# Intra-block GLA scores computed per 32-key strip: column-tiled matmuls, folded masks and a compact diagonal buffer

A Trainium2 kernel in Tile, reviewed for correctness before it was run.

## The reference

~~~python
import jax, jax.numpy as jnp
from jax import lax
import numpy as np
D_MODEL = 2048
BATCH = 1
SEQ = 256
DEPTH = 1
MEM_LEN = 256
EPS = 1e-6
GLA_HEADS = 4
GLA_DK = 128
GLA_DV = 256
GLA_WIDTH = GLA_HEADS * GLA_DV
GLA_KWIDTH = GLA_HEADS * GLA_DK
GLA_CHUNK = 64
GK_RANK = 16
GK_NORMALIZER = 16.0
FOX_HEADS = 8
FOX_DH = 64
FOX_WIDTH = FOX_HEADS * FOX_DH
FOX_BLOCK = 128
FORGET_BIAS_INIT = 3.0
MEM_HEADS = 4
MEM_DH = 128
MEM_WIDTH = MEM_HEADS * MEM_DH
N_BRANCH = 3
MIX_WIDTH = GLA_WIDTH + FOX_WIDTH + MEM_WIDTH
IN_SIZES = (
    GLA_KWIDTH, GLA_KWIDTH, GLA_WIDTH, GLA_WIDTH, GK_RANK,
    FOX_WIDTH, FOX_WIDTH, FOX_WIDTH, FOX_HEADS, FOX_WIDTH,
    MEM_WIDTH, MEM_WIDTH,
    N_BRANCH * D_MODEL,
)
IN_COLS = int(sum(IN_SIZES))
IN_OFFSETS = tuple(int(v) for v in np.cumsum(IN_SIZES)[:-1])
BRANCH_ROWS = (0, GLA_WIDTH, GLA_WIDTH + FOX_WIDTH, MIX_WIDTH)
kernel_name = "hybrid_gla_fox_mem_gated_merge"
def rmsnorm(x, gain):
    xf = x.astype(jnp.float32)
    out = xf * lax.rsqrt(jnp.mean(xf * xf, axis=-1, keepdims=True) + EPS)
    return (out * gain.astype(jnp.float32)).astype(x.dtype)
def gla_chunked(q, k, v, g):
    B, S, H, DK = q.shape
    DV = v.shape[-1]
    C = GLA_CHUNK
    N = S // C
    def to_chunks(t):
        return t.astype(jnp.float32).reshape(B, N, C, H, -1).transpose(1, 0, 3, 2, 4)
    qc, kc, vc, gc = to_chunks(q * (DK ** -0.5)), to_chunks(k), to_chunks(v), to_chunks(g)
    causal = jnp.tril(jnp.ones((C, C), dtype=bool))
    def step(state, inp):
        qi, ki, vi, gi = inp
        b = jnp.cumsum(gi, axis=2)
        o_inter = jnp.einsum('bhcd,bhde->bhce', qi * jnp.exp(b), state)
        diff = b[:, :, :, None, :] - b[:, :, None, :, :]
        decay = jnp.exp(jnp.where(causal[None, None, :, :, None], diff, -jnp.inf))
        scores = jnp.einsum('bhid,bhjd,bhijd->bhij', qi, ki, decay)
        o_intra = jnp.einsum('bhij,bhje->bhie', scores, vi)
        b_last = b[:, :, -1:, :]
        k_dec = ki * jnp.exp(b_last - b)
        state = state * jnp.exp(b_last[:, :, 0, :, None]) + jnp.einsum('bhcd,bhce->bhde', k_dec, vi)
        return state, o_inter + o_intra
    state0 = jnp.zeros((B, H, DK, DV), jnp.float32)
    _, outs = lax.scan(step, state0, (qc, kc, vc, gc))
    return outs.transpose(1, 0, 3, 2, 4).reshape(B, S, H, DV)
def forgetting_attention(q, k, v, log_f):
    B, S, H, Dh = q.shape
    nb = S // FOX_BLOCK
    c = jnp.cumsum(log_f, axis=1).transpose(0, 2, 1)
    kh = k.transpose(0, 2, 1, 3)
    vh = v.transpose(0, 2, 1, 3)
    q_blocks = q.transpose(0, 2, 1, 3).reshape(B, H, nb, FOX_BLOCK, Dh).transpose(2, 0, 1, 3, 4)
    cq_blocks = c.reshape(B, H, nb, FOX_BLOCK).transpose(2, 0, 1, 3)
    key_pos = jnp.arange(S)
    scale = Dh ** -0.5
    def block(args):
        qb, cqb, idx = args
        s = jnp.einsum('bhqd,bhkd->bhqk', qb, kh).astype(jnp.float32) * scale
        s = s + cqb[..., None] - c[:, :, None, :]
        q_pos = idx * FOX_BLOCK + jnp.arange(FOX_BLOCK)
        s = jnp.where(key_pos[None, :] <= q_pos[:, None], s, -jnp.inf)
        p = jax.nn.softmax(s, axis=-1)
        return jnp.einsum('bhqk,bhkd->bhqd', p.astype(vh.dtype), vh)
    out = lax.map(block, (q_blocks, cq_blocks, jnp.arange(nb)))
    return out.transpose(1, 0, 3, 2, 4).reshape(B, S, H, Dh)
def memory_attention(q, mem_k, mem_v):
    s = jnp.einsum('bqhd,bkhd->bhqk', q, mem_k).astype(jnp.float32) * (q.shape[-1] ** -0.5)
    p = jax.nn.softmax(s, axis=-1)
    return jnp.einsum('bhqk,bkhd->bqhd', p.astype(mem_v.dtype), mem_v)
def setup_inputs(seed: int = 0) -> dict:
    key = jax.random.key(seed)
    ks = jax.random.split(key, 16)
    f32 = jnp.float32
    x = jax.random.normal(ks[0], (BATCH, SEQ, D_MODEL), f32)
    mem = jax.random.normal(ks[1], (BATCH, MEM_LEN, D_MODEL), f32)
    norm_gain = 1.0 + 0.02 * jax.random.normal(ks[2], (DEPTH, D_MODEL), f32)
    w_in = jax.random.normal(ks[3], (DEPTH, D_MODEL, IN_COLS), f32) * D_MODEL ** -0.5
    w_gk_up = jax.random.normal(ks[4], (DEPTH, GK_RANK, GLA_KWIDTH), f32) * GK_RANK ** -0.5
    b_gk = 0.1 * jax.random.normal(ks[5], (DEPTH, GLA_KWIDTH), f32)
    gla_norm_gain = 1.0 + 0.02 * jax.random.normal(ks[6], (DEPTH, GLA_DV), f32)
    b_f = FORGET_BIAS_INIT + 0.1 * jax.random.normal(ks[7], (DEPTH, FOX_HEADS), f32)
    mem_norm_gain = 1.0 + 0.02 * jax.random.normal(ks[8], (DEPTH, D_MODEL), f32)
    w_mem_kv = jax.random.normal(ks[9], (DEPTH, D_MODEL, 2 * MEM_WIDTH), f32) * D_MODEL ** -0.5
    kb = jax.random.split(ks[10], 3)
    w_branch = jnp.concatenate([
        jax.random.normal(kb[0], (DEPTH, GLA_WIDTH, D_MODEL), f32) * GLA_WIDTH ** -0.5,
        jax.random.normal(kb[1], (DEPTH, FOX_WIDTH, D_MODEL), f32) * FOX_WIDTH ** -0.5,
        jax.random.normal(kb[2], (DEPTH, MEM_WIDTH, D_MODEL), f32) * MEM_WIDTH ** -0.5,
    ], axis=1)
    w_out = jax.random.normal(ks[11], (DEPTH, D_MODEL, D_MODEL), f32) * D_MODEL ** -0.5
    final_gain = 1.0 + 0.02 * jax.random.normal(ks[12], (D_MODEL,), f32)
    return {"x": x, "mem": mem, "norm_gain": norm_gain, "w_in": w_in, "w_gk_up": w_gk_up,
            "b_gk": b_gk, "gla_norm_gain": gla_norm_gain, "b_f": b_f,
            "mem_norm_gain": mem_norm_gain, "w_mem_kv": w_mem_kv, "w_branch": w_branch,
            "w_out": w_out, "final_gain": final_gain}
def reference(x, mem, norm_gain, w_in, w_gk_up, b_gk, gla_norm_gain, b_f,
              mem_norm_gain, w_mem_kv, w_branch, w_out, final_gain):
    B, S, D = x.shape
    M = mem.shape[1]
    for l in range(DEPTH):
        h = rmsnorm(x, norm_gain[l])
        z = h @ w_in[l]
        (gq, gk_, gv, ggate, gdown, fq, fk, fv, flogit, fgate,
         mq, mgate, merge) = jnp.split(z, IN_OFFSETS, axis=-1)
        gk_log = jax.nn.log_sigmoid((gdown @ w_gk_up[l] + b_gk[l]).astype(jnp.float32)) / GK_NORMALIZER
        o_a = gla_chunked(gq.reshape(B, S, GLA_HEADS, GLA_DK), gk_.reshape(B, S, GLA_HEADS, GLA_DK),
                          gv.reshape(B, S, GLA_HEADS, GLA_DV), gk_log.reshape(B, S, GLA_HEADS, GLA_DK))
        o_a = rmsnorm(o_a, gla_norm_gain[l]).reshape(B, S, GLA_WIDTH).astype(x.dtype)
        o_a = o_a * jax.nn.silu(ggate)
        log_f = jax.nn.log_sigmoid((flogit + b_f[l]).astype(jnp.float32))
        o_b = forgetting_attention(fq.reshape(B, S, FOX_HEADS, FOX_DH), fk.reshape(B, S, FOX_HEADS, FOX_DH),
                                   fv.reshape(B, S, FOX_HEADS, FOX_DH), log_f)
        o_b = o_b.reshape(B, S, FOX_WIDTH) * jax.nn.silu(fgate)
        mkv = rmsnorm(mem, mem_norm_gain[l]) @ w_mem_kv[l]
        mk, mv = jnp.split(mkv, 2, axis=-1)
        o_c = memory_attention(mq.reshape(B, S, MEM_HEADS, MEM_DH), mk.reshape(B, M, MEM_HEADS, MEM_DH),
                               mv.reshape(B, M, MEM_HEADS, MEM_DH))
        o_c = o_c.reshape(B, S, MEM_WIDTH) * jax.nn.silu(mgate)
        gates = jax.nn.sigmoid(merge.reshape(B, S, N_BRANCH, D))
        wb = w_branch[l]
        y = (gates[:, :, 0] * (o_a @ wb[BRANCH_ROWS[0]:BRANCH_ROWS[1]])
             + gates[:, :, 1] * (o_b @ wb[BRANCH_ROWS[1]:BRANCH_ROWS[2]])
             + gates[:, :, 2] * (o_c @ wb[BRANCH_ROWS[2]:BRANCH_ROWS[3]]))
        x = x + y @ w_out[l]
    return rmsnorm(x, final_gain)
_drawn_inputs = setup_inputs
def setup_inputs(seed=0):
    import zlib
    import numpy as np
    out = dict(_drawn_inputs(seed))
    spreads = {}
    factors = {'norm_gain': 4.143,
     'b_gk': 4.278,
     'gla_norm_gain': 32.192,
     'b_f': 64.0,
     'mem_norm_gain': 8.0,
     'final_gain': 8.414}
    for name, (base, spread) in spreads.items():
        noise = np.random.default_rng([zlib.crc32(name.encode()), seed]).standard_normal(out[name].shape)
        drawn = base * np.exp(spread * noise) if base else spread * noise
        out[name] = __import__('jax').numpy.asarray(drawn.astype(out[name].dtype))
    for name, factor in factors.items():
        out[name] = (out[name] * factor).astype(out[name].dtype)
    return out
~~~

## The kernel before

This version passed the check below.

Parts that the change does not touch are left out, as marked.

~~~python
import math
from contextlib import ExitStack
import numpy as np
import concourse.bass as bass
import concourse.tile as tile
from concourse import mybir
from concourse._compat import with_exitstack
F32 = mybir.dt.float32
F32R = mybir.dt.float32r
AF = mybir.ActivationFunctionType
ALU = mybir.AluOpType
AX = mybir.AxisListType
P = 128
S = 256
NT = S // P
D = 2048
KT = D // P
NB = 512
EPS = 1e-6
OFF = {}
_o = 0
for _n, _w in (
    ("gq", 512), ("gk", 512), ("gv", 1024), ("ggate", 1024), ("gdown", 16),
    ("fq", 512), ("fk", 512), ("fv", 512), ("flogit", 8), ("fgate", 512),
    ("mq", 512), ("mgate", 512), ("merge", 3 * D),
):
    OFF[_n] = _o
    _o += _w
IN_COLS = int(_o)
ORDER = [("in", OFF["gq"]), ("in", OFF["gk"]), ("in", OFF["gv"]), ("in", OFF["gv"] + NB),
         ("in", OFF["fq"]), ("in", OFF["fk"]), ("in", OFF["fv"]),
         ("kv", 0), ("kv", NB), ("in", OFF["mq"]),
         ("in", OFF["ggate"]), ("in", OFF["ggate"] + NB), ("in", OFF["fgate"]), ("in", OFF["mgate"])]
for _n in range(4):
    ORDER += [("in", OFF["merge"] + _b * D + _n * NB) for _b in range(3)]
    ORDER.append(("br", _n * NB))
ORDER += [("out", _n * NB) for _n in range(4)]
C_GAIN, C_MGAIN, C_BGK, C_GLAG, C_BF, C_N = 0, 16, 32, 36, 38, 39
QS = 128 ** -0.5
N_WARM = 7
STEPS = (32, 8, 2)
Q_OFF = (0, 96, 160)
Q_N = 192
BR_KT = (range(0, 8), range(8, 12), range(12, 16))
@with_exitstack
def body(ctx, tc, xw, memT, xn, memn, wall, wsm, wup, cst, fgain, out):
    nc = tc.nc
    MM = nc.tensor.matmul
    cpool = ctx.enter_context(tc.tile_pool(name="cpool", bufs=1))
    wpool = ctx.enter_context(tc.tile_pool(name="wpool", bufs=4))
    hpool = ctx.enter_context(tc.tile_pool(name="hpool", bufs=1))
    apool = ctx.enter_context(tc.tile_pool(name="apool", bufs=14))
    bpool = ctx.enter_context(tc.tile_pool(name="bpool", bufs=8))
    spool = ctx.enter_context(tc.tile_pool(name="spool", bufs=2))
    ps_acc = ctx.enter_context(tc.tile_pool(name="ps_acc", bufs=4, space=bass.MemoryType.PSUM))
    ps_att = ctx.enter_context(tc.tile_pool(name="ps_att", bufs=4, space=bass.MemoryType.PSUM))
    ctx.enter_context(tc.manual_schedule())
    uid = [0]
    def nm(s):
        uid[0] += 1
        return f"{s}{uid[0]}"
    def a4(shape, dt=F32):
        return apool.tile(shape, dt, tag="a4", name=nm("a"))
    def a2(shape, dt=F32):
        return bpool.tile(shape, dt, tag="a2", name=nm("b"))
    def acc():
        return ps_acc.tile([P, NB], F32, tag="acc", name=nm("acc"))
    def att():
        return ps_att.tile([P, NB], F32, tag="att", name=nm("att"))
    class Lane(list):
        skip = 0
        def pull(self):
            if self.skip > 0:
                self.skip -= 1
                return
            while self:
                try:
                    self.skip = (next(self[0]) or 1) - 1
                    return
                except StopIteration:
                    self.pop(0)
# ... lines 82 to 90 left out
    def pull():
        post.pull()
        side.pull()
        main.pull()
    def split_w(src, hi, lo, cast=nc.scalar.copy):
        cast(hi, src)
        nc.vector.tensor_tensor(out=lo, in0=src, in1=hi.bitcast(F32), op=ALU.subtract)
    N_STREAM = len(ORDER) - 1
    raws, parts, last_w = {}, {}, {}
    done = [0, 0, 0]
    def whole(q):
        if q not in last_w:
            last_w[q] = tuple(hpool.tile([P, 4, NB], F32R, tag=f"{t}12_{q}", name=nm("last")) for t in "xm")
        return last_w[q]
    def w_load(upto):
        while done[0] <= min(upto, 4 * N_STREAM + 1):
# ... lines 107 to 109 left out
            if i:
                raws[done[0]] = wpool.tile([P, 4, NB], F32, tag="raw", name=nm("raw"), bufs=3)
                nc.sync.dma_start(raws[done[0]], wall[i - 1, :, 4 * q:4 * q + 4, :])
            done[0] += 1
    def w_cast(upto):
        while done[1] <= min(upto, 8 * N_STREAM + 3):
# ... lines 116 to 121 left out
            else:
                hi = wpool.tile([P, 2, NB], F32R, tag="hi", name=nm("hi"))
            if q < 4:
                lo = wpool.tile([P, 2, NB], F32R, tag="lo", name=nm("lo"))
                first_piece(q, s, hi, lo)
                done[2] += 1
                parts[n] = [hi, lo]
                if n == 7:
                    w_load(6)
            else:
                nc.scalar.copy(hi, raws[q][:, 2 * s:2 * s + 2, :])
                parts[n] = [hi]
    def w_sub(upto):
        while done[2] <= min(upto, 8 * N_STREAM + 3):
# ... lines 136 to 138 left out
            if n >= 8 * N_STREAM:
                lo = whole(q - 4 * N_STREAM + 2)[1][:, 2 * s:2 * s + 2, :]
            else:
                lo = wpool.tile([P, 2, NB], F32R, tag="lo", name=nm("lo"))
            nc.vector.tensor_tensor(out=lo, in0=raws[q][:, 2 * s:2 * s + 2, :], in1=parts[n][0].bitcast(F32),
                                    op=ALU.subtract)
            parts[n].append(lo)
            if s == 1:
                w_load(q + 3)
    nblk = [0]
    def w_block():
        i = nblk[0]
        nblk[0] += 1
        return i
    def w_kts(i, group=1):
        for p in range(8):
# ... lines 155 to 157 left out
            if group == 1:
                w_sub(n + 2)
            hi, lo = parts.pop(n)
            for k in range(2):
                yield 2 * p + k, hi[:, k, :], lo[:, k, :]
    def h_of(h, kt):
        return h[kt // 4][:, kt % 4]
    def natural(h, kts, wsrc):
        ps = [acc() for _ in range(NT)]
        first, last = kts[0], kts[-1]
        for kt, hi, lo in wsrc:
            hk = h_of(h, kt)
            for t in range(NT):
                h1 = hk[:, 0, t * P:(t + 1) * P]
                h2 = hk[:, 1, t * P:(t + 1) * P]
                MM(ps[t], lhsT=h1, rhs=hi, start=(kt == first), stop=False)
                MM(ps[t], lhsT=h1, rhs=lo, start=False, stop=False)
                MM(ps[t], lhsT=h2, rhs=hi, start=False, stop=(kt == last))
            pull()
        return ps
    def transposed(h, i, r, bank=acc, group=4):
        ps = [None] * 4
        held = []
        def copy(c):
            nc.scalar.copy(r[:, c, :], ps[c][:, S:])
        def add(c):
            nc.vector.tensor_tensor(out=r[:, c, :], in0=ps[c][:, :S], in1=r[:, c, :], op=ALU.add)
        for kt, hi, lo in w_kts(i, group // 2 or 1):
            held.append((kt, hi, lo))
            if len(held) < group:
                continue
            def high(c):
                if ps[c] is None:
                    ps[c] = bank()
                for kt, hi, lo in held:
                    MM(ps[c], lhsT=hi[:, c * P:(c + 1) * P], rhs=h_of(h, kt).rearrange("p a s -> p (a s)"),
                       start=(kt == 0), stop=False, skip_group_check=True)
# ... lines 195 to 228 left out
    def rsqrt(r, m4, n):
        p = spool.tile([P, n], F32, tag="nw_p", name=nm("nwp"))
        u = spool.tile([P, n], F32, tag="nw_u", name=nm("nwu"))
# ... lines 232 to 237 left out
    def rms_of(src, col, stage):
        ssq = spool.tile([P, NT, 2], F32, tag="ssq", name=nm("ssq"))
        held = []
        for wait in (5, 2):
            t = len(held) // 2
            for c in range(2):
                held.append(stage())
                nc.sync.dma_start(held[-1], src[:, t, c * 1024:(c + 1) * 1024])
            yield wait
        for i, raw in enumerate(held):
            nc.scalar.activation(raw, raw, AF.Square, accum_out=ssq[:, i // 2, i % 2:i % 2 + 1])
            yield (1, 4, 1, 1)[i]
        ms = spool.tile([P, NT], F32, tag="ms", name=nm("ms"))
        nc.vector.tensor_tensor(out=ms, in0=ssq[:, :, 0], in1=ssq[:, :, 1], op=ALU.add)
        nc.vector.tensor_scalar(ms, ms, 4.0 / D, 4 * EPS, ALU.mult, ALU.add)
        yield from rsqrt(col, ms, NT)
    def row_of(col, row, wait=2):
        dg = a2([P, NT, P])
        for t in range(NT):
            nc.vector.tensor_scalar(dg[:, t, :], ident, col[:, t:t + 1], None, ALU.mult)
        yield wait
        ps = att()
        MM(ps[:, :S], lhsT=ones, rhs=dg.rearrange("p t s -> p (t s)"), start=True, stop=True)
        yield 1
        nc.scalar.copy(row, ps[:, :S])
        yield 1
    cs = cpool.tile([P, C_N], F32, name="cs")
    nc.scalar.dma_start(cs, cst)
    warm = cpool.tile([P, 1], F32, name="warm")
    nc.gpsimd.memset(warm, 1.0)
    x12 = []
    nc.scalar.preload_act_table_set("natural_log_exp_and_others")
    ident = cpool.tile([P, P], F32, name="ident")
    ones = cpool.tile([P, P], F32, name="ones")
    nc.vector.memset(ones, 1.0)
    nc.gpsimd.affine_select(out=ident, in_=ones, pattern=[[-1, P]],
                            compare_op=ALU.is_equal, fill=0.0, base=0,
                            channel_multiplier=1)
    warm_ps = att()
    for _ in range(N_WARM):
        MM(warm_ps[:, :P], lhsT=ones, rhs=ones, start=True, stop=True)
    def high_x(h, raw, k, gc):
        nc.scalar.activation(h[:, k, 0, :], raw, AF.Copy, scale=gc)
    def low_x(h, raw, k, gc):
        nc.vector.scalar_tensor_tensor(out=h[:, k, 1, :], in0=raw, scalar=gc,
                                       in1=h[:, k, 0, :].bitcast(F32), op0=ALU.mult, op1=ALU.subtract)
    def new_h(tag, g):
        return hpool.tile([P, 4, 2, S], F32R, tag=f"{tag}{g}", name=nm(tag))
# ... lines 286 to 304 left out
    def first_piece(g, s, hi, lo):
# ... lines 306 to 308 left out
        both = hpool.tile([P, 8 * S], F32, tag=f"m12_{p % 4}", name=nm("xw"))
        both = both[:, :6 * S].rearrange("p (k c) -> p k c", k=2)
        step = 1 if g < 2 else 2
        for k in range(0, 2, step):
            ks, kts = slice(k, k + step), slice(2 * p + k, 2 * p + k + step)
            cut = (0, S, 2 * S, 3 * S) if kts.start == 0 else (0, 3 * S)
            for a, b in zip(cut, cut[1:]):
                nc.sync.dma_start(both[:, ks, a:b], xw[:, kts, a:b])
            for j in range(k, k + step):
                kt = 2 * p + j
                high_x(x12[g], both[:, j, :S], kt % 4, cs[:, C_GAIN + kt:C_GAIN + kt + 1])
                low_x(x12[g], both[:, j, :S], kt % 4, cs[:, C_GAIN + kt:C_GAIN + kt + 1])
                for a in ((0, S) if kt == 0 else (0,)):
                    sl = slice(a, S if kt == 0 and a == 0 else NB)
                    split_w(both[:, j, S + sl.start:S + sl.stop], hi[:, j, sl], lo[:, j, sl])
        if (g, s) == (2, 1):
            nc.sync.dma_start(wsr, wsm)
            nc.sync.dma_start(w3r, wup)
    zs = []
    wsr = cpool.tile([P, KT, 24], F32, name="wsr")
    w3r = a2([96, 512])
    w3 = cpool.tile([96, 512], F32R, name="w3")
    sm = cpool.tile([64, S], F32, name="sm")
    def small():
        for g in range(2):
            z0 = a4([P, 8, P], F32)
            nc.gpsimd.memset(z0, 0.0)
            ws = a4([P, 8, P], F32R)
            nc.gpsimd.tensor_copy(ws, z0)
            zs.append(ws)
        yield 15
        for g in range(2):
            ws, wr = zs[g], wsr[:, 8 * g:8 * g + 8, :]
            for (a, b, wdt) in ((0, 0, 16), (32, 16, 8)):
                nc.vector.tensor_copy(ws[:, :, a:a + wdt], wr[:, :, b:b + wdt])
                nc.vector.tensor_tensor(out=ws[:, :, 64 + a:64 + a + wdt], in0=wr[:, :, b:b + wdt],
                                        in1=ws[:, :, a:a + wdt].bitcast(F32), op=ALU.subtract)
                yield 1
        nc.scalar.copy(w3, w3r)
        nc.vector.tensor_tensor(out=w3[32:64], in0=w3r[32:64], in1=w3[32:64].bitcast(F32), op=ALU.subtract)
        yield 2
        sp = att()
        for kt in range(KT):
            MM(sp, lhsT=zs[kt // 8][:, kt % 8, :], rhs=h_of(x12, kt).rearrange("p a s -> p (a s)"),
               start=(kt == 0), stop=(kt == KT - 1))
            if kt % 4 == 3:
                yield 1
        nc.scalar.copy(sm, sp[0:64, S:])
        nc.vector.tensor_tensor(out=sm, in0=sp[0:64, :S], in1=sm, op=ALU.add)
        nc.vector.tensor_tensor(out=sm, in0=sp[64:128, :S], in1=sm, op=ALU.add)
        yield 1
    xcol = cpool.tile([P, NT], F32, name="xcol")
    xrow = cpool.tile([P, S], F32, name="xrow")
    mcol = cpool.tile([P, NT], F32, name="mcol")
    mrow = cpool.tile([P, S], F32, name="mrow")
    G = {}
    def scale_T(r, row, by=1.0):
        nc.vector.scalar_tensor_tensor(out=r, in0=r, scalar=by, in1=row.unsqueeze(1).to_broadcast([P, 4, S]),
                                       op0=ALU.mult, op1=ALU.mult)
    def proj_T(h, *then):
        r = a4([P, 4, S])
        transposed(h, w_block(), r)
        for t in then:
            post.append(t(r))
        return r
    def scaled(row, by=1.0):
        def then(r):
            yield 1
            scale_T(r, row(), by)
        return then
    def proj_N(h, col):
        ps = natural(h, range(KT), w_kts(w_block()))
        r = a4([P, NT, NB])
        def evac():
            for t in range(NT):
                nc.scalar.activation(r[:, t, :], ps[t], AF.Copy, scale=col[:, t:t + 1])
                yield 1
        post.append(evac())
        return r
    gmask = cpool.tile([P, len(STEPS), Q_N], F32, name="gmask")
    gpair = cpool.tile([P, 64], F32, name="gpair")
    dpool = ctx.enter_context(tc.tile_pool(name="dpool", bufs=1, space=bass.MemoryType.DRAM))
    drow = dpool.tile([1, 8 * S], F32, name="drow")
    def make_masks():
        nc.gpsimd.memset(gmask, 1.0)
        for li, s in enumerate(STEPS):
            for b in range(3):
                w, nb = (3 - b) * s, 32 // s
                mk_ = gmask[:, li, Q_OFF[b]:Q_OFF[b] + nb * w].rearrange("p (b s) -> p b s", s=w)
                nc.gpsimd.affine_select(out=mk_, in_=mk_, pattern=[[-4 * s, nb], [0, w]],
                                        compare_op=ALU.is_ge, fill=0.0, base=-b * s, channel_multiplier=1)
                nc.gpsimd.affine_select(out=mk_, in_=mk_, pattern=[[4 * s, nb], [0, w]],
                                        compare_op=ALU.is_ge, fill=0.0, base=(b + 1) * s - 1, channel_multiplier=-1)
        nc.gpsimd.affine_select(out=gpair, in_=ones[:, :64], pattern=[[-2, 64]], compare_op=ALU.is_equal,
                                fill=0.0, base=0, channel_multiplier=1)
    def scale_first():
        yield from rms_of(xn, xcol, lambda: a4([P, 1024]))
        yield from row_of(xcol, xrow)
        nc.vector.tensor_tensor(out=sm, in0=sm, in1=xrow[0:64], op=ALU.mult)
        scale_T(G["q"], xrow, QS)
        yield 1
        G["row"] = xrow
    def log_sigmoid(*args):
        for dst, u, tmp in args:
            nc.scalar.activation(tmp, u, AF.Abs)
        for dst, u, tmp in args:
            nc.scalar.activation(tmp, tmp, AF.Exp, scale=-1.0)
        yield 3
        nc.scalar.preload_act_table_set("natural_log")
        for dst, u, tmp in args:
            nc.scalar.activation(tmp, tmp, AF.Ln, bias=1.0)
        nc.scalar.preload_act_table_set("natural_log_exp_and_others")
        yield 3
        for dst, u, tmp in args:
            nc.vector.scalar_tensor_tensor(out=dst, in0=u, scalar=0.0, in1=tmp,
                                           op0=ALU.min, op1=ALU.subtract)
        yield 1
    def gla_decay():
# ... lines 427 to 429 left out
        fc = G["fc"] = cpool.tile([64, 2, S], F32, name="fc")
        z3 = a2([96, S], F32R)
        nc.scalar.copy(z3[0:32], sm[0:32])
        nc.scalar.copy(z3[32:64], sm[0:32])
        nc.vector.tensor_tensor(out=z3[64:96], in0=sm[0:32], in1=z3[0:32].bitcast(F32), op=ALU.subtract)
        yield 2
        for c in range(2):
            ps = att()
            for j in range(2):
                h = 2 * c + j
                MM(ps[:, j * S:(j + 1) * S], lhsT=w3[:, h * P:(h + 1) * P], rhs=z3,
                   start=True, stop=True)
            yield 1
            for j in range(2):
                h = 2 * c + j
                nc.vector.tensor_scalar(gu[:, h, :], ps[:, j * S:(j + 1) * S],
                                        cs[:, C_BGK + h:C_BGK + h + 1], None, ALU.add)
        nc.vector.tensor_scalar(fl, fl, cs[32:40, C_BF:C_BF + 1], None, ALU.add)
        yield 1
        one = a4([P, 4, S])
        nc.gpsimd.memset(one, 1.0)
        nc.gpsimd.memset(one.rearrange("p h (t i) -> p h t i", t=2)[:, :, :, 0:1], 0.0)
        yield from log_sigmoid((gu, gu, gt), (fc[32:40, 1, :], fl, fc[32:40, 0, :]))
        gB = a4([P, 1024])
        for c in range(2):
            nc.vector.tensor_tensor_scan(out=gB[:, c * 512:(c + 1) * 512],
                                         data0=one[:, 2 * c:2 * c + 2].rearrange("p h s -> p (h s)"),
                                         data1=gu[:, 2 * c:2 * c + 2].rearrange("p h s -> p (h s)"),
                                         initial=0.0, op0=ALU.mult, op1=ALU.add)
            yield 1
        G["B"] = gB
    def fox_decay():
        fc = G["fc"]
        nc.vector.tensor_tensor_scan(out=fc[32:40, 0, :], data0=ones[32:40, 0:1].to_broadcast([8, S]),
                                     data1=fc[32:40, 1, :], initial=0.0, op0=ALU.mult, op1=ALU.add)
        nc.vector.tensor_scalar(fc[32:40, 1, :], fc[32:40, 0, :], -1.0, None, ALU.mult)
        nc.sync.dma_start(drow.rearrange("o (h s) -> (o h) s", h=8), fc[32:40, 1, :])
        yield 2
    def fox_masks():
        first = a4([P, 8, P])
        second = [a4([P, 4, S]) for _ in range(2)]
        rows = drow.rearrange("o (h s) -> o h s", h=8)
        nc.sync.dma_start(first, rows[:, :, :P].to_broadcast([P, 8, P]))
        for g in range(2):
            nc.sync.dma_start(second[g], rows[:, 4 * g:4 * g + 4, :].to_broadcast([P, 4, S]))
        for tri in (first, second[0][:, :, P:], second[1][:, :, P:]):
            nc.gpsimd.affine_select(out=tri, in_=tri, pattern=[[0, tri.shape[1]], [-1, P]], compare_op=ALU.is_ge,
                                    fill=-1e30, base=0, channel_multiplier=1)
        G["fmask"] = lambda h, t: second[h // 4][:, h % 4, :] if t else first[:, h, :]
        yield 1
    def gla_scores():
        gB, gq, gk = G["B"], G["q"], G["k"]
        gqf, gkf = gq.rearrange("p h s -> p (h s)"), gk.rearrange("p h s -> p (h s)")
        B4 = gB.rearrange("p (h t i) -> p h t i", h=4, t=2)
        def blocks(x, half, s):
            return x[:, 512 * half:512 * half + 512].rearrange("p (b s) -> p b s", s=s)
        def of_q(Q, b, s):
            w = (3 - b) * s
            return Q[:, :, Q_OFF[b]:Q_OFF[b] + 32 * (3 - b)].rearrange("p e (b s) -> p e b s", s=w)
        def later(x, half, b, s):
            v = blocks(x, half, 4 * s)[:, :, (b + 1) * s:]
            return v.rearrange("p (e b) s -> p e b s", e=4)
        def prep_keys(s):
            E = a4([P, 1024])
            Bv = gB.rearrange("p (b s) -> p b s", s=s)
            nc.vector.tensor_tensor(out=E.rearrange("p (b s) -> p b s", s=s),
                                    in0=Bv[:, :, s - 1:s].to_broadcast([P, 1024 // s, s]), in1=Bv,
                                    op=ALU.subtract)
            return E
        def prep_queries(s, half):
            Q = a4([P, 4, Q_N])
            for b in range(3):
                w, nb = (3 - b) * s, 32 // s
                end = blocks(gB, half, 4 * s)[:, :, (b + 1) * s - 1:(b + 1) * s]
                nc.vector.tensor_tensor(
                    out=of_q(Q, b, s), in0=later(gB, half, b, s),
                    in1=end.rearrange("p (e b) s -> p e b s", e=4).to_broadcast([P, 4, nb, w]),
                    op=ALU.subtract)
            return Q
        def times_q(Q, s, half):
            for b in range(3):
                nc.vector.tensor_tensor(out=of_q(Q, b, s), in0=of_q(Q, b, s),
                                        in1=later(gqf, half, b, s), op=ALU.mult)
        def pick(v, u):
            return v[:, :, u].rearrange("p (e b) -> p e b", e=4)
        def prep_pairs(half):
            Q = a4([P, 4, Q_N])
            Bh = blocks(gB, half, 2)
            nc.vector.tensor_tensor(out=Q[:, :, :64], in0=pick(Bh, 1), in1=pick(Bh, 0), op=ALU.subtract)
            nc.scalar.copy(Q[:, :, 64:], gqf[:, 512 * half:512 * half + 512].rearrange(
                "p (e i) -> p e i", e=4))
            return Q
        def times_odd(Q, half):
            nc.vector.tensor_tensor(out=Q[:, :, :64], in0=Q[:, :, :64],
                                    in1=pick(blocks(gqf, half, 2), 1), op=ALU.mult)
        gA = G["A"] = a4([P, 8, P])
        nc.gpsimd.memset(gA, 0.0)
        U32 = mybir.dt.uint32
        cd = a4([P, 4, 2, P])
        nc.vector.tensor_tensor(out=cd[:, :, 0, :], in0=B4[:, :, 0, P - 1:P].to_broadcast([P, 4, P]),
                                in1=B4[:, :, 0, :], op=ALU.subtract)
        yield 2
        nc.scalar.activation(cd[:, :, 0, :], cd[:, :, 0, :], AF.Exp, scale=1.0 / 16)
        nc.scalar.activation(cd[:, :, 1, :], B4[:, :, 1, :], AF.Exp, scale=1.0 / 16)
        yield 3
        nc.vector.tensor_tensor(out=cd[:, :, 0, :], in0=cd[:, :, 0, :], in1=gk[:, :, :P], op=ALU.mult)
        nc.vector.tensor_tensor(out=cd[:, :, 1, :], in0=cd[:, :, 1, :], in1=gq[:, :, P:], op=ALU.mult)
        yield 2
        ps = att()
        for h in range(4):
            MM(ps[:, h * P:(h + 1) * P], lhsT=cd[:, h, 0, :], rhs=cd[:, h, 1, :], start=True, stop=True)
        yield 1
        gX = G["X"] = a2([P, 4, P])
        nc.scalar.copy(gX, ps.rearrange("p (a b) -> p a b", a=4))
        yield from fox_decay()
        for li in range(len(STEPS) + 1):
            s = STEPS[li] if li < len(STEPS) else None
            Qs = []
            if s:
                E = prep_keys(s)
                yield 2
                nc.scalar.activation(E, E, AF.Exp, scale=1.0 / 16)
                Qs.append(prep_queries(s, 0))
                yield 2
                nc.vector.tensor_tensor(out=E, in0=E, in1=gkf, op=ALU.mult)
                nc.scalar.activation(Qs[0], Qs[0], AF.Exp, scale=1.0 / 16)
                yield 2
                Qs.append(prep_queries(s, 1))
                yield 2
                nc.scalar.activation(Qs[1], Qs[1], AF.Exp, scale=1.0 / 16)
                times_q(Qs[0], s, 0)
                yield 2
                times_q(Qs[1], s, 1)
                yield 2
            else:
                E = gkf
                for half in range(2):
                    Qs.append(prep_pairs(half))
                yield 2
                for half in range(2):
                    odd = Qs[half][:, :, :64]
                    nc.scalar.activation(odd, odd, AF.Exp, scale=1.0 / 16)
                yield 2
                for half in range(2):
                    times_odd(Qs[half], half)
                yield 2
            for c in range(4):
                ps = att()[:, :2 * Q_N].rearrange("p (a b) -> p a b", a=2)
                for j in range(2):
                    e = 2 * c + j
                    MM(ps[:, j, :], lhsT=E[:, e * P:(e + 1) * P], rhs=Qs[c // 2][:, e % 4, :],
                       start=True, stop=True)
                A2 = gA[:, 2 * c:2 * c + 2, :]
                if s:
                    places = [(A2.rearrange("p a (b s) -> p a b s", s=4 * s)[:, :, :, (b + 1) * s:],
                               gmask[:, li, Q_OFF[b]:Q_OFF[b] + 32 * (3 - b)].rearrange(
                                   "p (b s) -> p b s", s=(3 - b) * s),
                               ps[:, :, Q_OFF[b]:Q_OFF[b] + 32 * (3 - b)].rearrange(
                                   "p a (b s) -> p a b s", s=(3 - b) * s)) for b in range(3)]
                else:
                    places = [(A2.rearrange("p a (b s) -> p a b s", s=2)[:, :, :, 1], gpair, ps[:, :, :64]),
                              (A2, ident, ps[:, :, 64:])]
                yield 1
                for dst, mask, src in places:
                    nc.vector.copy_predicated(
                        dst, mask.bitcast(U32).unsqueeze(1).to_broadcast(list(src.shape)), src)
            yield 1
    def gla_out():
        oa = G["o"] = [a4([P, 1024]) for _ in range(NT)]
        gss = cpool.tile([P, NT, 4], F32, name="gss")
        for t in range(NT):
            for c in range(2):
                ps = att()
                for j in range(2):
                    h = 2 * c + j
                    o = ps[:, j * 256:(j + 1) * 256]
                    vs = slice(j * 256, (j + 1) * 256)
                    if t == 1:
                        MM(o, lhsT=G["X"][:, h, :], rhs=gv[c][:, 0, vs], start=True, stop=False)
                    MM(o, lhsT=G["A"][:, 2 * h + t, :], rhs=gv[c][:, t, vs], start=(t == 0), stop=True)
                yield 1
                nc.vector.tensor_copy(oa[t][:, c * NB:(c + 1) * NB], ps)
                for j in range(2):
                    h = 2 * c + j
                    junk = a2([P, 256])
                    nc.scalar.activation(junk, ps[:, j * 256:(j + 1) * 256], AF.Square,
                                         accum_out=gss[:, t, h:h + 1])
                yield 1
        nc.vector.tensor_scalar(gss, gss, 4.0 / 256, 4 * EPS, ALU.mult, ALU.add)
        yield 4
        grs = cpool.tile([P, NT, 4], F32, name="grs")
# ... lines 621 to 623 left out
    def fox():
        ob = G["ob"] = a4([P, 4, S])
        sums = cpool.tile([P, 8, NT], F32, name="fsum")
        mx = cpool.tile([P, 8, NT], F32, name="fmx")
        tiles = ((0, slice(0, P)), (1, slice(P, 3 * P)))
        sbs, pts = {}, {}
        pss, sbs, tps, pts = {}, {}, {}, {}
        def scores(p):
            for e in range(2):
                pss[2 * p + e] = att()
            for t, sl in tiles:
                for e in range(2):
                    q_, k_ = (x[64 * e:64 * e + 64, p, :] for x in (fq, fk))
                    MM(pss[2 * p + e][:, sl], lhsT=q_[:, t * P:(t + 1) * P], rhs=k_[:, :(t + 1) * P],
                       start=True, stop=True)
        def masked(h):
            sb = sbs[h] = a2([P, 3 * P])
            for t, sl in tiles:
                nc.vector.tensor_tensor_reduce(
                    out=sb[:, sl], in0=pss[h][:, sl], in1=G["fmask"](h, t), scale=1.0, scalar=-3e38,
                    op0=ALU.add, op1=ALU.max, accum_out=mx[:, h, t:t + 1])
            nc.vector.tensor_scalar(mx[:, h, :], mx[:, h, :], -1.0, None, ALU.mult)
        def exps(h):
            for t, sl in tiles:
                nc.scalar.activation(sbs[h][:, sl], sbs[h][:, sl], AF.Exp, bias=mx[:, h, t:t + 1],
                                     accum_out=sums[:, h, t:t + 1])
        def normed(h):
# ... lines 651 to 653 left out
        def trans(h):
            tps[h] = att()
            for c in range(3):
                nc.tensor.transpose(tps[h][:, c * P:(c + 1) * P], sbs[h][:, c * P:(c + 1) * P], ident)
        def moved(h):
            pts[h] = a2([P, 3 * P])
            nc.vector.tensor_copy(pts[h], tps[h][:, :3 * P])
        def values(p):
            po = att()
            for a, b, j, sl in ((0, S, 0, slice(0, S)), (P, S, 1, slice(S, 3 * P))):
                for e in range(2):
                    h = 2 * p + e
                    MM(po[64 * e:64 * e + 64, a:b], lhsT=fv[:, j, h * 64:(h + 1) * 64], rhs=pts[h][:, sl],
                       start=(j == 0), stop=(j == 1), skip_group_check=True)
            return po
        for k in range(6):
            this, last = (2 * k, 2 * k + 1), (2 * k - 2, 2 * k - 1)
            if k >= 2:
                po = values(k - 2)
                yield 1
                nc.scalar.copy(ob[:, k - 2, :], po[:, :S])
            if 1 <= k < 5:
                for h in last:
# ... lines 677 to 693 left out
    def memory():
        om = G["om"] = a4([P, 4, S])
        mx = cpool.tile([P, 4, NT], F32, name="mmx")
        sums = cpool.tile([P, 4, NT], F32, name="msum")
        prs, pts = {}, {}
        yield 5
        for h in range(6):
            if h >= 2:
                if h % 2 == 0:
                    po = att().rearrange("p (h s) -> p h s", h=2)
                for m in range(2):
                    MM(po[:, h % 2, :], lhsT=mv[:, m, (h - 2) * P:(h - 1) * P], rhs=pts[h - 2][:, m, :],
                       start=(m == 0), stop=(m == 1))
                yield 1
                if h % 2 == 1:
                    nc.scalar.copy(om[:, h - 3:h - 1, :], po)
            if 1 <= h < 5:
                pt_ps = att().rearrange("p (m s) -> p m s", m=2)
                for m in range(2):
                    for t in range(NT):
                        nc.tensor.transpose(pt_ps[:, m, t * P:(t + 1) * P],
                                            prs[h - 1][:, t, m * P:(m + 1) * P], ident)
                yield 1
                pt = pts[h - 1] = a2([P, 2, S])
                nc.vector.tensor_copy(pt, pt_ps)
            if h < 4:
                ps = att().rearrange("p (t s) -> p t s", t=NT)
                pr = prs[h] = a2([P, NT, S])
                for t in range(NT):
                    MM(ps[:, t, :], lhsT=mqT[:, h, t * P:(t + 1) * P], rhs=mkT[:, h, :], start=True, stop=True)
                yield 1
                nc.vector.tensor_reduce(mx[:, h, :], ps, AX.X, ALU.max)
                nc.vector.tensor_scalar(mx[:, h, :], mx[:, h, :], -QS, None, ALU.mult)
                yield 1
                for t in range(NT):
                    nc.scalar.activation(pr[:, t, :], ps[:, t, :], AF.Exp, bias=mx[:, h, t:t + 1], scale=QS,
                                         accum_out=sums[:, h, t:t + 1])
                yield 2
# ... lines 732 to 736 left out
    def to_T(first, src, gain):
        for c in range(4):
            ct = first + c
            g, k = ct // 4, ct % 4
            if oT[g] is None:
                oT[g] = hpool.tile([P, 4, 2, S], F32R, tag=f"m12_{g}", name=nm("oT"))
            ps = att()
            for t in range(NT):
                nc.tensor.transpose(ps[:, t * P:(t + 1) * P], src(c, t), ident)
            yield 1
            sc = gain(c)
            nc.scalar.activation(oT[g][:, k, 0, :], ps[:, :S], AF.Copy, scale=sc)
            nc.vector.scalar_tensor_tensor(out=oT[g][:, k, 1, :], in0=ps[:, :S], scalar=sc,
                                           in1=oT[g][:, k, 0, :].bitcast(F32), op0=ALU.mult, op1=ALU.subtract)
    def silu_gate(dst, rstd):
        ps = natural(x12, range(KT), w_kts(w_block()))
        def evac():
# ... lines 754 to 771 left out
    def silu_gate_T(key, g):
        def then(z):
# ... lines 774 to 782 left out
            oT[g] = hpool.tile([P, 4, 2, S], F32R, tag=f"m12_{g}", name=nm("oT"))
# ... lines 784 to 864 left out
    fs = [cpool.tile([P, 6], F32, name=f"fs{t}") for t in range(NT)]
    SQ = float((4.0 / D) ** 0.5)
# ... lines 867 to 876 left out
    def finish(t, n_sums, last=None):
        f = spool.tile([P, 6], F32, tag="fin", name=nm("fin"))
# ... lines 879 to 899 left out
    def y_of(kt):
        return yT[kt // 4][(kt % 4) // 2][:, kt % 2]
    def out_mm(ps, kt, t, hi, lo):
        yy = y_of(kt)
        h1 = yy[:, 0, t * P:(t + 1) * P]
# ... lines 905 to 909 left out
    def late_loads():
        held = []
        def last_quarter(q):
            held.append(hpool.tile([P, 4, NB], F32, tag="mx"[q] + "12_3", name=nm("lraw")))
# ... lines 914 to 1006 left out
def kernel(**inputs):
# ... lines 1008 to 1011 left out
    args = [nc.dram_tensor(k, v.shape, mybir.dt.from_np(v.dtype), kind="ExternalInput").ap()
            for k, v in arrays.items()]
    args.append(nc.dram_tensor("out", (S, D), F32, kind="ExternalOutput").ap())
# ... lines 1015 to 1019 left out
~~~

## The change

The old code multiplied all 128 keys of a tile against every packed query set and let masks discard most of the products. The new code issues one matmul per 32-key strip, placed at PSUM partitions 0, 32, 64 or 96, against only the queries that strip needs. The 32-step level lands directly in its upper block positions and is merged into `gA` under one block mask. The finer levels use 48 queries per strip, share a single bank for all eight tiles, collect in a small `gD`, and are copied into the diagonal blocks of `gA` at the end.

~~~diff
--- before.py
+++ after.py
@@ -38,9 +38,8 @@
 C_GAIN, C_MGAIN, C_BGK, C_GLAG, C_BF, C_N = 0, 16, 32, 36, 38, 39
 QS = 128 ** -0.5
 N_WARM = 7
 STEPS = (32, 8, 2)
-Q_OFF = (0, 96, 160)
 Q_N = 192
 BR_KT = (range(0, 8), range(8, 12), range(12, 16))
 @with_exitstack
 def body(ctx, tc, xw, memT, xn, memn, wall, wsm, wup, cst, fgain, out):
@@ -384,24 +383,30 @@
                 nc.scalar.activation(r[:, t, :], ps[t], AF.Copy, scale=col[:, t:t + 1])
                 yield 1
         post.append(evac())
         return r
-    gmask = cpool.tile([P, len(STEPS), Q_N], F32, name="gmask")
-    gpair = cpool.tile([P, 64], F32, name="gpair")
+    gblock = cpool.tile([P, P], F32, name="gblock")
+    gmask = [cpool.tile([P, 3, 4 * n], F32, name=f"gmask{n}") for n in (1, 4)]
+    gpair = cpool.tile([P, 1, 64], F32, name="gpair")
+    gdiag = cpool.tile([P, 1, P], F32, name="gdiag")
     dpool = ctx.enter_context(tc.tile_pool(name="dpool", bufs=1, space=bass.MemoryType.DRAM))
     drow = dpool.tile([1, 8 * S], F32, name="drow")
     def make_masks():
-        nc.gpsimd.memset(gmask, 1.0)
-        for li, s in enumerate(STEPS):
-            for b in range(3):
-                w, nb = (3 - b) * s, 32 // s
-                mk_ = gmask[:, li, Q_OFF[b]:Q_OFF[b] + nb * w].rearrange("p (b s) -> p b s", s=w)
-                nc.gpsimd.affine_select(out=mk_, in_=mk_, pattern=[[-4 * s, nb], [0, w]],
-                                        compare_op=ALU.is_ge, fill=0.0, base=-b * s, channel_multiplier=1)
-                nc.gpsimd.affine_select(out=mk_, in_=mk_, pattern=[[4 * s, nb], [0, w]],
-                                        compare_op=ALU.is_ge, fill=0.0, base=(b + 1) * s - 1, channel_multiplier=-1)
-        nc.gpsimd.affine_select(out=gpair, in_=ones[:, :64], pattern=[[-2, 64]], compare_op=ALU.is_equal,
-                                fill=0.0, base=0, channel_multiplier=1)
+        nc.gpsimd.affine_select(out=gblock.rearrange("p (b s) -> p b s", s=32),
+                                in_=ones.rearrange("p (b s) -> p b s", s=32), pattern=[[32, 4], [0, 32]],
+                                compare_op=ALU.is_ge, fill=0.0, base=-1, channel_multiplier=-1)
+        for mk_, s in zip(gmask, STEPS[1:]):
+            nc.gpsimd.memset(mk_, 1.0)
+            for sign, base in ((1, 0), (-1, s - 1)):
+                nc.gpsimd.affine_select(out=mk_, in_=mk_, pattern=[[-sign * s, 3], [-4 * sign * s, 32 // s]],
+                                        compare_op=ALU.is_ge, fill=0.0, base=base, channel_multiplier=sign)
+        nc.gpsimd.affine_select(out=gpair[:, 0, :], in_=ones[:, :64], pattern=[[-2, 64]],
+                                compare_op=ALU.is_equal, fill=0.0, base=0, channel_multiplier=1)
+        nc.gpsimd.tensor_copy(gdiag[:, 0, :], ident)
+        for mk_ in (*gmask, gpair, gdiag):
+            n = mk_.shape[2]
+            for w in (n // 2, n // 4):
+                nc.gpsimd.tensor_tensor(out=mk_[:, :, :w], in0=mk_[:, :, :w], in1=mk_[:, :, w:2 * w], op=ALU.add)
     def scale_first():
         yield from rms_of(xn, xcol, lambda: a4([P, 1024]))
         yield from row_of(xcol, xrow)
         nc.vector.tensor_tensor(out=sm, in0=sm, in1=xrow[0:64], op=ALU.mult)
@@ -483,13 +488,15 @@
         B4 = gB.rearrange("p (h t i) -> p h t i", h=4, t=2)
         def blocks(x, half, s):
             return x[:, 512 * half:512 * half + 512].rearrange("p (b s) -> p b s", s=s)
         def of_q(Q, b, s):
-            w = (3 - b) * s
-            return Q[:, :, Q_OFF[b]:Q_OFF[b] + 32 * (3 - b)].rearrange("p e (b s) -> p e b s", s=w)
+            w, n = (3 - b) * s, Q_N if s == 32 else Q_N // 4
+            v = Q.rearrange("p e (j c) -> p (e j) c", c=n)
+            lo = sum((3 - i) * n // 6 for i in range(b))
+            return v[:, :, lo:lo + (3 - b) * n // 6].rearrange("p e (b s) -> p e b s", s=w)
         def later(x, half, b, s):
             v = blocks(x, half, 4 * s)[:, :, (b + 1) * s:]
-            return v.rearrange("p (e b) s -> p e b s", e=4)
+            return v.rearrange("p (e b) s -> p e b s", b=max(8 // s, 1))
         def prep_keys(s):
             E = a4([P, 1024])
             Bv = gB.rearrange("p (b s) -> p b s", s=s)
             nc.vector.tensor_tensor(out=E.rearrange("p (b s) -> p b s", s=s),
@@ -498,33 +505,35 @@
             return E
         def prep_queries(s, half):
             Q = a4([P, 4, Q_N])
             for b in range(3):
-                w, nb = (3 - b) * s, 32 // s
                 end = blocks(gB, half, 4 * s)[:, :, (b + 1) * s - 1:(b + 1) * s]
+                dst = of_q(Q, b, s)
                 nc.vector.tensor_tensor(
-                    out=of_q(Q, b, s), in0=later(gB, half, b, s),
-                    in1=end.rearrange("p (e b) s -> p e b s", e=4).to_broadcast([P, 4, nb, w]),
+                    out=dst, in0=later(gB, half, b, s),
+                    in1=end.rearrange("p (e b) s -> p e b s", b=dst.shape[2]).to_broadcast(list(dst.shape)),
                     op=ALU.subtract)
             return Q
         def times_q(Q, s, half):
             for b in range(3):
                 nc.vector.tensor_tensor(out=of_q(Q, b, s), in0=of_q(Q, b, s),
                                         in1=later(gqf, half, b, s), op=ALU.mult)
+        def odd(x):
+            return x.rearrange("p e (j c) -> p (e j) c", j=4)[:, :, :16]
         def pick(v, u):
-            return v[:, :, u].rearrange("p (e b) -> p e b", e=4)
+            return v[:, :, u].rearrange("p (e b) -> p e b", b=16)
         def prep_pairs(half):
             Q = a4([P, 4, Q_N])
             Bh = blocks(gB, half, 2)
-            nc.vector.tensor_tensor(out=Q[:, :, :64], in0=pick(Bh, 1), in1=pick(Bh, 0), op=ALU.subtract)
-            nc.scalar.copy(Q[:, :, 64:], gqf[:, 512 * half:512 * half + 512].rearrange(
-                "p (e i) -> p e i", e=4))
+            nc.vector.tensor_tensor(out=odd(Q), in0=pick(Bh, 1), in1=pick(Bh, 0), op=ALU.subtract)
+            nc.scalar.copy(Q.rearrange("p e (j c) -> p (e j) c", j=4)[:, :, 16:], blocks(gqf, half, 32))
             return Q
         def times_odd(Q, half):
-            nc.vector.tensor_tensor(out=Q[:, :, :64], in0=Q[:, :, :64],
-                                    in1=pick(blocks(gqf, half, 2), 1), op=ALU.mult)
+            nc.vector.tensor_tensor(out=odd(Q), in0=odd(Q), in1=pick(blocks(gqf, half, 2), 1), op=ALU.mult)
         gA = G["A"] = a4([P, 8, P])
         nc.gpsimd.memset(gA, 0.0)
+        gD = a2([P, 8, 32])
+        nc.gpsimd.memset(gD, 0.0)
         U32 = mybir.dt.uint32
         cd = a4([P, 4, 2, P])
         nc.vector.tensor_tensor(out=cd[:, :, 0, :], in0=B4[:, :, 0, P - 1:P].to_broadcast([P, 4, P]),
                                 in1=B4[:, :, 0, :], op=ALU.subtract)
@@ -566,35 +575,45 @@
                 for half in range(2):
                     Qs.append(prep_pairs(half))
                 yield 2
                 for half in range(2):
-                    odd = Qs[half][:, :, :64]
-                    nc.scalar.activation(odd, odd, AF.Exp, scale=1.0 / 16)
+                    nc.scalar.activation(odd(Qs[half]), odd(Qs[half]), AF.Exp, scale=1.0 / 16)
                 yield 2
                 for half in range(2):
                     times_odd(Qs[half], half)
                 yield 2
-            for c in range(4):
-                ps = att()[:, :2 * Q_N].rearrange("p (a b) -> p a b", a=2)
-                for j in range(2):
-                    e = 2 * c + j
-                    MM(ps[:, j, :], lhsT=E[:, e * P:(e + 1) * P], rhs=Qs[c // 2][:, e % 4, :],
-                       start=True, stop=True)
-                A2 = gA[:, 2 * c:2 * c + 2, :]
-                if s:
-                    places = [(A2.rearrange("p a (b s) -> p a b s", s=4 * s)[:, :, :, (b + 1) * s:],
-                               gmask[:, li, Q_OFF[b]:Q_OFF[b] + 32 * (3 - b)].rearrange(
-                                   "p (b s) -> p b s", s=(3 - b) * s),
-                               ps[:, :, Q_OFF[b]:Q_OFF[b] + 32 * (3 - b)].rearrange(
-                                   "p a (b s) -> p a b s", s=(3 - b) * s)) for b in range(3)]
-                else:
-                    places = [(A2.rearrange("p a (b s) -> p a b s", s=2)[:, :, :, 1], gpair, ps[:, :, :64]),
-                              (A2, ident, ps[:, :, 64:])]
-                yield 1
-                for dst, mask, src in places:
-                    nc.vector.copy_predicated(
-                        dst, mask.bitcast(U32).unsqueeze(1).to_broadcast(list(src.shape)), src)
-            yield 1
+            if li == 0:
+                pss = [att().rearrange("p (e i) -> p e i", e=4) for _ in range(2)]
+                off, n_q = (0, 96, 160), 3
+            else:
+                ps = att()[:, :8 * 48].rearrange("p (e i) -> p e i", e=8)
+                off, n_q = (0, 48, 96, 144), 4
+            for e in range(8):
+                for j in range(n_q):
+                    n = 96 - 32 * j if li == 0 else 48
+                    dst = pss[e // 4][:, e % 4, P - n:] if li == 0 else ps[:, e, :]
+                    MM(dst[32 * j:32 * j + 32], lhsT=E[:, e * P + 32 * j:e * P + 32 * j + 32],
+                       rhs=Qs[e // 4][:, e % 4, off[j]:off[j] + n], start=True, stop=True,
+                       skip_group_check=True)
+            if li == 0:
+                places = [(gA[:, 4 * c:4 * c + 4, :], gblock.unsqueeze(1), pss[c]) for c in range(2)]
+            elif s:
+                m = gmask[li - 1][:, :, :8 // s or 1]
+                places = [(gD.rearrange("p e (b s) -> p e b s", s=4 * s)[:, :, :, (b + 1) * s:],
+                           m[:, b:b + 1, :].unsqueeze(3),
+                           ps[:, :, (0, 24, 40)[b]:(24, 40, 48)[b]].rearrange("p e (b s) -> p e b s", s=(3 - b) * s))
+                          for b in range(3)]
+            else:
+                places = [(gD.rearrange("p e (b s) -> p e b s", s=2)[:, :, :, 1], gpair[:, :, :16], ps[:, :, :16]),
+                          (gD, gdiag[:, :, :32], ps[:, :, 16:])]
+            yield 1
+            for dst, mask, src in places:
+                nc.vector.copy_predicated(dst, mask.bitcast(U32).to_broadcast(list(src.shape)), src)
+            yield 3
+        for j in range(4):
+            q = slice(32 * j, 32 * j + 32)
+            (nc.scalar.copy if j % 2 else nc.vector.tensor_copy)(gA[q, :, q], gD[q])
+        yield 9
     def gla_out():
         oa = G["o"] = [a4([P, 1024]) for _ in range(NT)]
         gss = cpool.tile([P, NT, 4], F32, name="gss")
         for t in range(NT):
~~~

## The check

The check is the build for the chip, then a run in the instruction-level simulator with its race detector on. The run must end, and the outputs must be finite and agree with the reference within bounds. The ways it can end:

A. it passes
B. a data race: two accesses to the same memory (SBUF, PSUM or DRAM) that nothing orders, a PSUM bank conflict among them
C. a semaphore race: a wait that different increments can meet, or an increment or clear that is not ordered with a wait and can change what the wait sees
D. deadlock or hang: instructions wait on each other for ever, whether the build finds the cycle, the simulator stops, or the run times out
E. NaN or inf turns up in an output or on the way
F. wrong values: finite, but they differ from the reference by more than the check allows
G. a read of memory that was never written or still holds another tile's data, or an access out of bounds
H. the build refuses the kernel: no space, an operand or instruction that the hardware rules do not allow, or a check of the builder such as low-precision accumulation
I. the chip stops the program with an error

## The review, before the run

**Query packing.** For s=32, `of_q` gives n=192, offsets 0/96/160 and widths 96/64/32, matching `off = (0, 96, 160)`. For s=8 and s=2, n=48, the offsets are 0/24/40 and the widths 24/16/8. `later` yields [P,16,1,w] for s=8 and [P,16,4,w] for s=2, the same shapes as `of_q`. Group (e%4, j) starts at 48j, which matches `off = (0, 48, 96, 144)`. `odd`, `pick` and the 32-wide copy give 16+32=48. Safe.

**Masks.** `gblock` keeps p <= 32b-1, the strict upper blocks. Each `gmask` entry is 1 on exactly one group per partition, so the two folds (4→2→1 and 16→8→4) stay 0 or 1 and leave p mod 32. `gpair` folds 64→16 and `gdiag` 128→32. The broadcasts [P,1,k,1]→[P,8,k,w] fit source and destination. Safe.

**Fine levels in PSUM.** `ps` is [P,8,48]. The loops e<8, j<4 write all 128 partitions and all 384 columns that are read. Every matmul is its own start/stop group, so clearing written-bits elsewhere in the bank harms nothing. Safe.

**The 32-step level in PSUM.** This place deserves the least trust. `pss` holds two fresh `att()` tiles viewed as [P,4,128]. With `n_q = 3`, `dst = pss[e // 4][:, e % 4, P - n:]` and `dst[32 * j:32 * j + 32]`, the writes per tile e are:
- j=0: partitions 0–31, columns 32–127
- j=1: partitions 32–63, columns 64–127
- j=2: partitions 64–95, columns 96–127

Partitions 96–127 are never written. Neither are columns 0–31 on any partition, nor the lower blocks. That is 6 of 16 blocks written and 10 not.

The reader is `places = [(gA[:, 4 * c:4 * c + 4, :], gblock.unsqueeze(1), pss[c]) ...]`, so `copy_predicated` takes the whole [P,4,128] as its source operand. `gblock` is zero exactly on the unwritten blocks, so the selected values are right. The operand's access pattern still covers bytes that this tile never wrote.

The four `att` slots have already rotated through `warm_ps`, `sp`, the decay products and the `cd` product. The stale bytes therefore belong to earlier tiles, and the simulator refuses reads of those. A predicate limits the write to `gA`; nothing in the code limits the read of `pss[c]`. The old version never did this, because each matmul filled all 128 partitions of the 2×192 columns it read. The forecast rests on the read check applying to the full source operand.

**Column tiling.** fp32 output at partition 64 already works in fox `values`. Starts at 32 and 96 with M=32 are allowed by the Trainium skill's TensorE page. The builder could still object to 96, at small risk.

**Ordering.** Tile supplies the semaphores: PE to DVE on `pss`/`ps`, GpSimd memsets to DVE on `gA`/`gD`, then DVE and ACT writes to disjoint 32-partition strips of `gA` before `gla_out`. No race found.

**Slots.** `gD` holds one more of the eight `a2` buffers through the scores. `pss` holds two of the four `att` banks across one `yield 1`. The bodies of `memory` and `fox` that are visible hold few tiles at once. The tail now uses 4×4+9=25 pulls against 20 before. A deadlock or late key is possible but unlikely.

**Final copy and numerics.** `gA[q, :, q]` takes `gD[q]`, the diagonal blocks that level 0 left at zero. The products are the same fp32 products as before, with fewer discarded.

A 27%, B 2%, C 1%, D 4%, E 5%, F 3%, G 50%, H 7%, I 1%

Forecast: G

## The result

The version read memory that it had not written, or went out of bounds.

~~~text
RuntimeError: Attempt to read data for psum tensor att166_1111 (id: 23) accessed memory that's potentially conflicting with
  - att19_175 (line 68, id: 3)
  - att85_632 (line 68, id: 11)
~~~

## The repair

A later version passed the same check. Against the failing version:

~~~diff
--- before.py
+++ after.py
@@ -378,28 +378,24 @@
     def proj_N(h, col):
         ps = natural(h, range(KT), w_kts(w_block()))
         r = a4([P, NT, NB])
         def evac():
             for t in range(NT):
                 nc.scalar.activation(r[:, t, :], ps[t], AF.Copy, scale=col[:, t:t + 1])
                 yield 1
         post.append(evac())
         return r
-    gblock = cpool.tile([P, P], F32, name="gblock")
     gmask = [cpool.tile([P, 3, 4 * n], F32, name=f"gmask{n}") for n in (1, 4)]
     gpair = cpool.tile([P, 1, 64], F32, name="gpair")
     gdiag = cpool.tile([P, 1, P], F32, name="gdiag")
     dpool = ctx.enter_context(tc.tile_pool(name="dpool", bufs=1, space=bass.MemoryType.DRAM))
     drow = dpool.tile([1, 8 * S], F32, name="drow")
     def make_masks():
-        nc.gpsimd.affine_select(out=gblock.rearrange("p (b s) -> p b s", s=32),
-                                in_=ones.rearrange("p (b s) -> p b s", s=32), pattern=[[32, 4], [0, 32]],
-                                compare_op=ALU.is_ge, fill=0.0, base=-1, channel_multiplier=-1)
         for mk_, s in zip(gmask, STEPS[1:]):
             nc.gpsimd.memset(mk_, 1.0)
             for sign, base in ((1, 0), (-1, s - 1)):
                 nc.gpsimd.affine_select(out=mk_, in_=mk_, pattern=[[-sign * s, 3], [-4 * sign * s, 32 // s]],
                                         compare_op=ALU.is_ge, fill=0.0, base=base, channel_multiplier=sign)
         nc.gpsimd.affine_select(out=gpair[:, 0, :], in_=ones[:, :64], pattern=[[-2, 64]],
                                 compare_op=ALU.is_equal, fill=0.0, base=0, channel_multiplier=1)
         nc.gpsimd.tensor_copy(gdiag[:, 0, :], ident)
         for mk_ in (*gmask, gpair, gdiag):
@@ -589,29 +585,35 @@
                 off, n_q = (0, 48, 96, 144), 4
             for e in range(8):
                 for j in range(n_q):
                     n = 96 - 32 * j if li == 0 else 48
                     dst = pss[e // 4][:, e % 4, P - n:] if li == 0 else ps[:, e, :]
                     MM(dst[32 * j:32 * j + 32], lhsT=E[:, e * P + 32 * j:e * P + 32 * j + 32],
                        rhs=Qs[e // 4][:, e % 4, off[j]:off[j] + n], start=True, stop=True,
                        skip_group_check=True)
             if li == 0:
-                places = [(gA[:, 4 * c:4 * c + 4, :], gblock.unsqueeze(1), pss[c]) for c in range(2)]
+                places = []
             elif s:
                 m = gmask[li - 1][:, :, :8 // s or 1]
                 places = [(gD.rearrange("p e (b s) -> p e b s", s=4 * s)[:, :, :, (b + 1) * s:],
                            m[:, b:b + 1, :].unsqueeze(3),
                            ps[:, :, (0, 24, 40)[b]:(24, 40, 48)[b]].rearrange("p e (b s) -> p e b s", s=(3 - b) * s))
                           for b in range(3)]
             else:
                 places = [(gD.rearrange("p e (b s) -> p e b s", s=2)[:, :, :, 1], gpair[:, :, :16], ps[:, :, :16]),
                           (gD, gdiag[:, :, :32], ps[:, :, 16:])]
             yield 1
+            if li == 0:
+                for j in range(3):
+                    q = slice(32 * j, 32 * j + 32)
+                    for c in range(2):
+                        (nc.scalar.copy if j == 1 else nc.vector.tensor_copy)(
+                            gA[q, 4 * c:4 * c + 4, q.stop:], pss[c][q, :, q.stop:])
             for dst, mask, src in places:
                 nc.vector.copy_predicated(dst, mask.bitcast(U32).to_broadcast(list(src.shape)), src)
             yield 3
         for j in range(4):
             q = slice(32 * j, 32 * j + 32)
             (nc.scalar.copy if j % 2 else nc.vector.tensor_copy)(gA[q, :, q], gD[q])
         yield 9
     def gla_out():
         oa = G["o"] = [a4([P, 1024]) for _ in range(NT)]
~~~

## Which parts matter

Each of these was run through the same check:

- only the part of the repair at lines 394 to 396 (from `nc.gpsimd.affine_select(out=gblock.rearrange("p (b s) -> p b s", s=32)`) of the failing version: was refused by the build ("  line 1031, in kernel: with tile.TileContext(nc) as tc:")
- only the part of the repair at lines 598 to 598 (from `places = [(gA[:, 4 * c:4 * c + 4, :], gblock.unsqueeze(1), pss[c]) for`) of the failing version: gave wrong values ("output 0 (1, 256, 2048): relative error 3.929e-01 (under 2e-2 is asked for); farthest at (0, 32, 1884): -16.26734161376953 for 27.502241134643555")
- only the part of the repair at lines 609 to 609 (from `for dst, mask, src in places:`) of the failing version: read memory that it had not written, or went out of bounds, as before
- the repair without its part at lines 387 to 387 (from `gblock = cpool.tile([P, P], F32, name="gblock")`) of the failing version: passed the check
- the repair without its part at lines 609 to 609 (from `for dst, mask, src in places:`) of the failing version: gave wrong values ("output 0 (1, 256, 2048): relative error 3.929e-01 (under 2e-2 is asked for); farthest at (0, 32, 1884): -16.26734161376953 for 27.502241134643555")

## Why

**The fault.** At the 32-step level (`li == 0`), the change writes part of each PSUM tile and then reads all of it. The two tiles are `pss = [att().rearrange("p (e i) -> p e i", e=4) for _ in range(2)]`, viewed as [128, 4, 128].

Here `off, n_q = (0, 96, 160), 3` and `n = 96 - 32 * j`. The target is `dst = pss[e // 4][:, e % 4, P - n:]`, of which only `dst[32 * j:32 * j + 32]` is written. For each `e`:
- j=0 fills partitions 0–31, columns 32–127.
- j=1 fills partitions 32–63, columns 64–127.
- j=2 fills partitions 64–95, columns 96–127.

That is 3+2+1 = 6 of the 16 32×32 blocks. The diagonal blocks, the lower blocks and the whole strip of partitions 96–127 stay unwritten.

The reader is `places = [(gA[:, 4 * c:4 * c + 4, :], gblock.unsqueeze(1), pss[c]) for c in range(2)]`, consumed by `nc.vector.copy_predicated`. Its source operand is the entire `pss[c]`. `gblock` is zero on the ten missing blocks, but it only decides what is stored in `gA`; the operand is still read in full.

The `att` tag has four slots, so the bank still carries bytes of earlier tiles. The simulator refused the read of `att166_1111` and named two earlier `att` tiles, `att19_175` and `att85_632`, as owners of what it would have read.

**What the runs of parts show.** Emptying `places` at this level (line 598 alone) removed the refusal. This identifies the reader, and shows that the finer levels' reads of `ps` are not refused. The output was then wrong, at relative error 3.929e-01, because nothing moved the 32-step scores into `gA`, whose upper blocks kept their memset zeros. The farthest error lies at row 32, the first row that has an earlier block.

Adding only the new copies (line 609 alone) left the refused read in place, and the same kind of failure came back. The repair without line 609 gave the same wrong values as line 598 alone. So lines 598 and 609 go together: the first takes away the bad read, the second supplies the data.

**Why it is a cure.** The new copies go `gA[q, 4 * c:4 * c + 4, q.stop:], pss[c][q, :, q.stop:]` for three strips. With `q.stop` equal to 32, 64 and 96, they read exactly the three rectangles that the matmuls write. No mask is needed, since the shape of the copy does its work. Choosing ScalarE for `j == 1` has no bearing on the fault.

**What does not matter.** The repair passed with the declaration of `gblock` left in, so deleting line 387 is tidying. Removing the `affine_select` that fills `gblock` (lines 394–396) while the predicated copy still used it was refused by the build. Only one traceback line is printed for that refusal; a tile that is read and never written would fit. No run of the repair with lines 394–396 kept is shown.

**Not settled.** The evidence does not show which earlier uses `att19_175` and `att85_632` were. It also does not show why two tiles are named; an older tile showing through where a newer one did not write would explain it.

## On a chip

Probably only the checker objects: the Trainium skill's PSUM page says that bytes a matmul does not write keep their old data and can be read by VectorE, and `gblock` is zero on every such block, so the stale values should not reach `gA`. This rests on that page and on the code's mask, and on `copy_predicated` storing nothing where the mask is zero; no chip run is shown.

## The review in hindsight

The review forecast G and named the right operand. The deciding step was to list the rectangles written per `j`, count "6 of 16 blocks written and 10 not", and then read the source of `copy_predicated` as the whole [P,4,128]. It kept the value question apart from the read question: "A predicate limits the write to `gA`; nothing in the code limits the read of `pss[c]`." The tool message names earlier `att` tiles, as the review expected.

It left one premise open, that the read check covers the full source operand even where the mask is zero. The run confirms that premise.

One statement is inexact. "Each `gmask` entry is 1 on exactly one group per partition" should say at most one: for a given `b`, only partitions with p mod 4s inside that step are set, and those in the last quarter of each 4s group are set for no `b`. The conclusion that the folds stay 0 or 1 still holds.

## What to carry to other kernels

When a change narrows what matmuls write into a PSUM tile, list the written rectangles by partition and column and compare them with the full access pattern of every reader. A zero mask in a predicated copy does not shrink the source that is read: the simulator refused this read although the mask was zero on every unwritten block. Where the written area is a staircase, copy each step with its own slice, so that the read matches the write and no mask is needed.
